# A change to a kernel

A Trainium2 kernel in raw Bass. Each change is traced through the code before it is run; then its result is given, and at the end why.

## The inputs

From the reference program:

~~~python
D_MODEL = 1024
BATCH = 1
SEQ = 512
DEPTH = 2
BLOCK_Q = 128
EPS = 1e-6
SB_HEADS = 8
SB_HEAD_DIM = 64
MLA_HEADS = 8
MLA_Q_LORA = 256
MLA_KV_LORA = 128
MLA_NOPE = 64
MLA_ROPE = 32
MLA_V = 64
ROPE_THETA = 10000.0
DSA_HEADS = 8
DSA_HEAD_DIM = 64
IDX_HEADS = 8
IDX_DIM = 32
TOPK_MAX = 256
REL_BUCKETS = 32
REL_MAX_DIST = 128
N_BRANCH = 3
BRANCH_WIDTH = 512
IN_SIZES = (SB_HEADS * SB_HEAD_DIM, SB_HEADS * SB_HEAD_DIM, SB_HEADS * SB_HEAD_DIM,
            MLA_Q_LORA, MLA_KV_LORA, MLA_ROPE,
            DSA_HEADS * DSA_HEAD_DIM, DSA_HEAD_DIM, DSA_HEAD_DIM,
            IDX_HEADS * IDX_DIM, IDX_DIM, IDX_HEADS,
            BRANCH_WIDTH, BRANCH_WIDTH, BRANCH_WIDTH,
            N_BRANCH * D_MODEL)
D_IN = sum(IN_SIZES)
kernel_name = 'hybrid_sb_mla_dsa_gated_block'
_gather_rows = jax.vmap(lambda a, i: a[i])
_drawn_inputs = setup_inputs
def setup_inputs(seed: int = 0) -> dict:
    key = jax.random.key(seed)
    ks = jax.random.split(key, 17)
    f32 = jnp.float32
    def nrm(k, shape, scale):
        return jax.random.normal(k, shape, f32) * scale
    def gain(k, shape):
        return 1.0 + 0.02 * jax.random.normal(k, shape, f32)
    x = jax.random.normal(ks[0], (BATCH, SEQ, D_MODEL), f32)
    offset = jax.random.randint(ks[1], (BATCH, 1), 0, 1024, dtype=jnp.int32)
    positions = offset + jnp.arange(SEQ, dtype=jnp.int32)[None, :]
    return {
        'x': x,
        'positions': positions,
        'norm_g': gain(ks[2], (DEPTH, D_MODEL)),
        'w_in': nrm(ks[3], (DEPTH, D_MODEL, D_IN), D_MODEL ** -0.5),
        'mla_q_norm_g': gain(ks[4], (DEPTH, MLA_Q_LORA)),
        'mla_kv_norm_g': gain(ks[5], (DEPTH, MLA_KV_LORA)),
        'mla_w_uq': nrm(ks[6], (DEPTH, MLA_Q_LORA, MLA_HEADS * (MLA_NOPE + MLA_ROPE)), MLA_Q_LORA ** -0.5),
        'mla_w_ukv': nrm(ks[7], (DEPTH, MLA_KV_LORA, MLA_HEADS * (MLA_NOPE + MLA_V)), MLA_KV_LORA ** -0.5),
        'mla_q_g': gain(ks[8], (DEPTH, MLA_NOPE + MLA_ROPE)),
        'mla_k_g': gain(ks[9], (DEPTH, MLA_NOPE + MLA_ROPE)),
        'dsa_q_g': gain(ks[10], (DEPTH, DSA_HEAD_DIM)),
        'dsa_k_g': gain(ks[11], (DEPTH, DSA_HEAD_DIM)),
        'rel_bias': nrm(ks[12], (REL_BUCKETS, DSA_HEADS), 0.5),
        'gate_b': nrm(ks[13], (DEPTH, N_BRANCH, D_MODEL), 0.02),
        'w_branch': nrm(ks[14], (DEPTH, N_BRANCH, BRANCH_WIDTH, D_MODEL), BRANCH_WIDTH ** -0.5),
        'w_out': nrm(ks[15], (DEPTH, D_MODEL, D_MODEL), D_MODEL ** -0.5),
    }
def setup_inputs(seed=0):
    import zlib
    import numpy as np
    out = dict(_drawn_inputs(seed))
    spreads = {}
    factors = {'norm_g': 3.956,
     'mla_q_norm_g': 8.0,
     'mla_kv_norm_g': 8.0,
     'mla_q_g': 8.0,
     'mla_k_g': 8.0,
     'dsa_q_g': 8.0,
     'dsa_k_g': 8.0,
     'gate_b': 8.0}
    for name, (base, spread) in spreads.items():
        noise = np.random.default_rng([zlib.crc32(name.encode()), seed]).standard_normal(out[name].shape)
        drawn = base * np.exp(spread * noise) if base else spread * noise
        out[name] = __import__('jax').numpy.asarray(drawn.astype(out[name].dtype))
    for name, factor in factors.items():
        out[name] = (out[name] * factor).astype(out[name].dtype)
    return out
~~~

## The kernel

This version passes the check below. Parts that the changes do not touch are left out, as marked.

~~~python
from contextlib import ExitStack
import math
import numpy as np
import concourse.bass as bass
from concourse import mybir
ALU = mybir.AluOpType
ACT = mybir.ActivationFunctionType
F32 = mybir.dt.float32
F32R = mybir.dt.float32r
BF16 = mybir.dt.bfloat16
I32 = mybir.dt.int32
AX_X = mybir.AxisListType.X
P = 128
D = 1024
S = 512
# ... lines 16 to 19 left out
HD = 64
# ... lines 21 to 29 left out
SIZES = dict(sa_q=512, sa_k=512, sa_v=512, c_q=Q_LORA, c_kv=KV_LORA, k_pe=ROPE, ds_q=512, ds_k=HD,
             ds_v=HD, ix_q=HEADS * IDX_DIM, ix_k=IDX_DIM, ix_w=HEADS, z=3 * BW, g=3 * D)
# ... lines 32 to 41 left out
STICK_SCALE = HD ** -0.5
# ... lines 43 to 52 left out
def constants():
# ... lines 54 to 57 left out
    ones = np.ones((P, P))
    per_head = (r[:, None] // HD == r[None, :] // HD) * 1.0
    first_qk = (r[:, None] < QK) * np.ones((P, P))
    big_eye = eye * -MASKED
    causal = np.where(r[None, :] > r[:, None], -1.0, 0.0)
    mats = np.concatenate([eye, suffix, all_later, ones, per_head, first_qk], 1)
# ... lines 64 to 75 left out
    return np.concatenate([mats, cols, big_eye, causal, take_hi, take_lo, take_k], 1).astype(np.float32)
N_MATS = 6
# ... lines 78 to 101 left out
FILL = ["c_kv", "sa_q2", "ds_k", "sa_q3", "sa_k2", "ds_q0", "sa_k3", "ds_q1", "c_q0", "c_q1", "ds_q2", "ds_q3"]
NORMED = [t for t in FILL if not t.startswith("sa")]
STEPS = N_STICK // 2
HALF_AT = {}
for _k in range(2 * len(FILL)):
    HALF_AT[2 * (_k // 3) + _k % 3 // 2, "abb"[_k % 3]] = (FILL[_k // 2], _k % 2)
DONE = {at: tile for at, (tile, part) in HALF_AT.items() if part}
NORM_AT = {at[0] + 1: tile for at, tile in DONE.items() if tile in NORMED}
EARLY = [tile for at, tile in DONE.items() if at[1] == "a" and tile in NORMED]
# ... lines 111 to 124 left out
    def tick(self, *event, by=1):
        self.n += by
        self.events[self.layer.l, event] = self.n
        return self.sem, by
    def also(self, *event):
        self.events[self.layer.l, event] = self.n
    def of(self, l, *event):
        return self.sem, self.known[self.name][l, event] if self.name in self.known else 1
    def at(self, *event):
        return self.of(self.layer.l, *event)
    def before(self, *event):
        return self.of(self.layer.l - 1, *event)
class Layer:
    l = 0
def build(nc, x, positions, norm_g, w_in, q_norm_g, kv_norm_g, w_uq, w_ukv, mla_q_g, mla_k_g,
          dsa_q_g, dsa_k_g, rel_bias, gate_b, w_branch, w_out, consts, out, bias_dram, known):
    signals = {}
    layer = Layer()
    ctx = ExitStack()
    with ctx:
        def signal(name):
            signals[name] = Signal(ctx.enter_context(nc.semaphore(name)), name, known, layer)
            return signals[name]
        arena_bytes = 207 * 1024
        arena_base = (nc.sbuf_base + 63) // 64 * 64
        ctx.enter_context(nc.sbuf_tensor("arena", [P, arena_bytes // 4], F32))
        base = arena_base
        cursor = [base]
        def place(name, shape, dt, at=None):
            size = int(np.prod(shape[1:])) * (2 if dt == BF16 else 4)
            size = (size + 31) // 32 * 32
            if at is None:
                at = cursor[0]
                cursor[0] += size
                assert cursor[0] <= base + arena_bytes, (name, cursor[0] - base)
            return nc.alloc_sbuf_tensor_at(name, shape, dt, offset=at), at + size
        def sb(name, shape, dt=F32):
            return place(name, shape, dt)[0]
        mats = sb("mats", [P, N_MATS * P + 4])
        eye, suffix_f, all_later_f, ones, per_head, first_qk = (
# ... lines 165 to 170 stand in the diff
        take = sb("take", [P, 3 * P], F32R)
        cos_sin = sb("cos_sin", [P, S])
        k_rope = sb("k_rope", [P, S])
        k_pe_sq = sb("k_pe_sq", [P, S])
        gains = sb("gains", [P, DEPTH, N_GAINS + 3 * KT])
        sp_tail_at = cursor[0]
        sp_tail = sb("sp_tail", [P, S], F32R)
        stat = sb("stat", [P, 64])
        x_sb = sb("x_sb", [P, ST, D])
        h_hi = sb("h_hi", [P, KT, S], F32R)
        h_lo = sb("h_lo", [P, KT, S], F32R)
        raw = sb("raw", [P, RAW, KT * SLAB])
        w_hi = sb("w_hi", [P, RING, KT * SLAB], F32R)
        w_lo = sb("w_lo", [P, RING, KT * SLAB], F32R)
        y_at = cursor[0]
        y = sb("y", [P, 8, S])
        u_at = cursor[0]
        ds_q = sb("ds_q", [P, 4, S])
        ds_k = sb("ds_k", [P, S])
        ds_v = sb("ds_v", [P, ST, HD])
        ix_w = sb("ix_w", [P, ST, HEADS])
        score = sb("score", [P, STRIPS])
        chosen_at = cursor[0]
        chosen = sb("chosen", [P, STRIPS], BF16)
        sa_q_at = cursor[0]
        sa_q = sb("sa_q", [P, 4, S])
        sa_k = sb("sa_k", [P, 4, S])
        sa_v_at = cursor[0]
        sa_v = sb("sa_v", [P, ST, BW])
        tile_bytes = S * 4
        q_head = place("q_head", [P, 2, S], F32, sa_q_at)[0]
        q_rs = place("q_rs", [P, S], F32, sa_q_at + 2 * tile_bytes)[0]
        kp_sq = place("kp_sq", [P, S], F32, sa_q_at + 3 * tile_bytes)[0]
        k_head = place("k_head", [P, K_RING, S], F32, sa_q_at + 4 * tile_bytes)[0]
        v_b = place("v_b", [P, ST, BW], F32, sa_v_at)[0]
        y_dsa = place("y_dsa", [P, 4, S], F32, sa_v_at)[0]
        lora_at = cursor[0]
        cq_hi = sb("cq_hi", [P, 2, S], F32R)
        cq_lo = sb("cq_lo", [P, 2, S], F32R)
        ckv_hi = sb("ckv_hi", [P, S], F32R)
        ckv_lo = sb("ckv_lo", [P, S], F32R)
# ... lines 212 to 219 stand in the diff
        tmp_at = cursor[0]
        soft3, at = place("soft", [P, 3, S], F32, tmp_at)
        sp_hi, at = place("sp_hi", [P, 2, STRIPS], F32R, at)
        gain_row = place("gain_row", [P, D], F32, at)[0]
        stick_a, end = place("stick_a", [P, 2, S], F32, at)
        probs, at = place("probs", [P, PR, S], F32, tmp_at)
        probs_even, at = place("probs_even", [P, STRIPS], F32, at)
        probs_odd, at = place("probs_odd", [P, ODD, S], F32, at)
        probs_dsa = place("probs_dsa", [P, 4, S], F32, tmp_at + PR * S * 4)[0]
        ix_q_hi, at = place("ix_q_hi", [P, 2, S], F32R, tmp_at)
        ix_q_lo, at = place("ix_q_lo", [P, 2, S], F32R, at)
        ix_k, at = place("ix_k_parts", [P, S], F32R, at)
        ix_relu, at = place("ix_relu", [P, 3, S], F32, at)
        ix_k_low, at = place("ix_k_low", [2 * IDX_DIM, S], F32R, at)
        assert at <= end, at - end
        ix_q = place("ix_q_parts", [P, HEADS, S], F32R, y_at)[0]
        soft4 = place("soft4", [P, S], F32, chosen_at)[0]
        soft = [soft3[:, 0, :], soft3[:, 1, :], soft3[:, 2, :], soft4[:, :]]
        sp_lo = place("sp_lo", [P, 4 * S], F32R, y_at + 4 * S * 4)[0]
# ... lines 239 to 243 left out
        assert cursor[0] <= base + arena_bytes, cursor[0] - base
        br_hi, at = place("br_hi", [P, 4, S], F32R, u_at)
        br_lo, at = place("br_lo", [P, 4, S], F32R, at)
        merged, at = place("merged", [P, KT, S], F32, at)
        assert at <= sa_v_at, (at, sa_v_at)
        gate, at = place("gate", [P, 4, S], F32, sa_v_at + 4 * S * 4)
        z_sig, at = place("z_sig", [P, 2, S], F32, at)
        m_lo, at = place("m_lo", [P, KT, S], F32R, at)
        assert at <= base + arena_bytes, at - base
# ... lines 253 to 256 left out
        pos_f, at = place("pos_f", [P, S], F32, norm_at)
        edge, at = place("edge", [P, P], F32, at)
        step_f, at = place("step_w", [P, 32], F32, at)
        prev_f, at = place("prev_w", [P, 32], F32, at)
        assert at <= norm_at + 2 * tile_bytes
        reach_v = place("reach_v", [P, 4, S], F32, sa_v_at)[0]
        reach_u = place("reach_u", [P, 4, S], F32, u_at)[0]
        reach_q = place("reach_q", [P, 2, S], F32, sa_q_at + 2 * tile_bytes)[0]
        reach_k = place("reach_k", [P, 2, S], F32, sa_q_at + 6 * tile_bytes)[0]
        bias_out = place("bias_out", [P, BIAS_OUT, S], F32, sa_v_at + 6 * S * 4)[0]
        ang = place("ang", [P, S], F32, lora_at)[0]
        turns = place("turns", [P, S], F32, lora_at + tile_bytes)[0]
        turned_by = place("turned_by", [P, S], F32, sp_tail_at)[0]
        take_f = place("take_f", [P, 5 * P], F32, sa_q_at + 4 * tile_bytes)[0]
        bank = [ctx.enter_context(nc.psum_tensor(f"bank{i}", [P, S], F32)) for i in range(8)]
        NORM, Y = 6, 7
        def out_bank(pair):
            return (NORM, Y)[pair % 2]
# ... lines 275 to 279 left out
        setup_dve = signal("setup_dve")
# ... lines 281 to 298 left out
        act_evac = signal("act_evac")
        dve_evac = signal("dve_evac")
        pool_work = signal("pool_work")
        norm_sum = signal("norm_sum")
# ... lines 303 to 350 left out
        def dbank(tile):
            if tile in ("ix_q1", "kp0"):
                return bank[2]
            if tile.startswith("kp"):
                return bank[TILE["qh0"] % 2]
            if tile.startswith("qh") and tile != "qh0":
                return bank[TILE["qh1"] % 2]
            i = TILE[tile] - FIRST_GATE
            return bank[TILE[tile] % 2] if i < 0 else bank[GATE_RING[i % 4]]
# ... lines 360 to 370 left out
        def reader(tile):
            if tile.startswith(("sa_q", "sa_k", "c_q0")):
# ... lines 373 to 380 left out
        def hslab(name, kt, a, b, hi=True, width=2 * P):
            t = w_hi if hi else w_lo
# ... lines 383 to 427 left out
        def rope_column(e, signal, i, g):
            column(e, signal, i, slice(0, QK), g)
            column(e, signal, i, slice(QK, QK + 16), g[:, NOPE + 16:QK])
            column(e, signal, i, slice(QK + 16, P), g[:, NOPE:NOPE + 16])
        block = ctx.enter_context(nc.Block())
        @block.sync
        def _(sp_eng):
            e = sp_eng
            layer.l = 0
            def pieces(name, l):
# ... lines 438 to 448 left out
                if name == "ckv_dsk":
                    return [cols(v256, 0, COL["c_kv"], P), cols(v256, P, COL["ds_k"], 2 * HD)]
# ... lines 451 to 457 left out
                if name == "ukv":
                    src = w_ukv[l].rearrange("p (h n) -> p h n", h=HEADS)
                    v = slot[:, 0:HEADS * P].rearrange("p (c h n) -> p c h n", c=2, h=HEADS)
                    return [(v[:, c, :, :], src[:, :, c * HD:c * HD + HD]) for c in range(2)]
# ... lines 462 to 473 left out
                elif name in ("ix_q", "c_q"):
# ... lines 475 to 478 left out
            def load(name):
# ... lines 480 to 483 left out
                elif l:
# ... lines 485 to 493 left out
            e.dma_start(mats[:, 0:P], consts[:, 0:P]).then_inc(*eye_in.tick(by=16))
# ... lines 495 to 501 left out
            e.dma_start(mats[:, P:], consts[:, P:N_MATS * P + 4]).then_inc(*consts_in.tick("mats", by=16))
            e.wait_ge(*setup_dve.at("steps_zero"))
# ... lines 504 to 514 left out
            def load_gains():
                with nc.allow_non_contiguous_dma(reason="one gain per partition, once"):
                    column(e, gains_in, 0, slice(0, P), kv_norm_g)
                    column(e, gains_in, 1, slice(0, P), q_norm_g[:, 0:P])
                    column(e, gains_in, 2, slice(0, P), q_norm_g[:, P:2 * P])
                    for i, g in ((5, dsa_q_g), (6, dsa_k_g)):
                        column(e, gains_in, i, slice(0, HD), g)
                        column(e, gains_in, i, slice(HD, P), g)
                    rope_column(e, gains_in, 3, mla_q_g)
                    rope_column(e, gains_in, 4, mla_k_g)
                    column(e, gains_in, 7, slice(HD, P), mla_k_g[:, 0:NOPE])
# ... lines 526 to 565 left out
        def last_use(name):
# ... lines 567 to 570 left out
            if name == "ckv_dsk":
                return dense, ("ds_k",)
# ... lines 573 to 587 left out
        def wait_ring_slot(e, name):
# ... lines 589 to 592 left out
            elif layer.l:
# ... lines 594 to 602 left out
        def split_lo(e, name, part=None):
# ... lines 604 to 606 left out
            e.tensor_tensor(w_lo[:, s % RING, a:b], raw[:, s % RAW, a:b],
                            w_hi[:, s % RING, a:b].bitcast(F32), ALU.subtract).then_inc(*lo_signal(name).tick(name))
# ... lines 609 to 638 left out
        def _(pe):
            layer.l = 0
            pe.wait_ge(*eye_in.at())
            def bias_groups(a, b):
                for G in range(a, b):
# ... lines 644 to 650 left out
                    for g in range(4 * G, 4 * G + 4):
                        r = slice(32 * (g % 4), 32 * (g % 4) + 32)
# ... lines 653 to 655 left out
            def turn(s):
                pe.wait_ge(*xn_ready.at(s))
                for j in range(2):
                    if s in SEQ[2:]:
                        pe.wait_ge(*h_lo_done.at(SEQ[SEQ.index(s) - 2], j))
                    elif layer.l and s == SEQ[1]:
# ... lines 662 to 668 left out
            for layer.l in range(DEPTH):
# ... lines 670 to 674 left out
                def tile_bank(tile):
                    if tile == "ix_q1":
                        return dbank(tile)
                    if tile == "kp0":
                        pe.wait_ge(*stick_prob.at(N_STICK - 3))
                        return dbank(tile)
# ... lines 681 to 683 left out
                    return dbank(tile)
# ... lines 685 to 691 left out
                def project(tile, name, a, m, width=2 * P, part=None, rows=slice(0, S)):
                    b = dbank(tile) if part == 1 or rows.stop <= S // 2 else tile_bank(tile)
# ... lines 694 to 696 left out
                first, second = slice(S // 2, S), slice(0, S // 2)
# ... lines 698 to 722 left out
                r = slice(IDX_DIM, 2 * IDX_DIM)
# ... lines 724 to 726 left out
                def take_heads(hs):
                    for h in hs:
                        r = slice(IDX_DIM * (h % 4), IDX_DIM * (h % 4) + IDX_DIM)
# ... lines 730 to 794 left out
                for j in range(2):
                    use(f"sa_v{j}")
                    for s in range(ST):
                        q = slice(s * P, (s + 1) * P)
# ... lines 799 to 811 left out
                place_of = {"c_kv": ("ckv_dsk", 0), "ds_k": ("ckv_dsk", P), "c_q0": ("c_q", 0), "c_q1": ("c_q", P)}
# ... lines 813 to 815 left out
                def norm(tile, weights, src, start=True, stop=True, k=P):
                    b = bank[3 if tile == LAST_NORM else NORM]
                    mm = pe.matmul(b[:, :], weights[0:k, :], src[0:k, :], start=start, stop=stop)
                    mm.then_inc(*norm_sum.tick(tile))
                def z_of(p):
                    for u, o, pair, kt, w in stick_units(p):
# ... lines 822 to 828 left out
                        r = slice(HD * o, HD * o + HD)
# ... lines 830 to 845 left out
                def pv_of(p):
                    for u, o, pair, kt, w in stick_units(p):
# ... lines 848 to 852 left out
                        pe.matmul(bank[Y][HD * o:HD * o + HD, kt * P:S], sa_v[:, kt, h * HD:(h + 1) * HD],
# ... lines 854 to 866 left out
                def values_b(s):
                    b = t_bank(s)
                    q = slice(s * P, (s + 1) * P)
# ... lines 870 to 882 left out
                def prep_k(p):
                    if p == 0:
                        use("ukv")
                    b = tile_bank(f"kp{p}")
                    two = slice(2 * p * NOPE, (2 * p + 2) * NOPE)
                    three(b[:, :], [(ukv[0][:, two], ukv[1][:, two], ckv_hi[:, :], ckv_lo[:, :])]
                          ).then_inc(*dense.tick(f"kp{p}"))
                def norm_q(h):
                    pe.wait_ge(*act_evac.at(f"qh{h}sq"))
                    if h >= 2:
                        pe.wait_ge(*act_evac.at(f"qh{h - 1}ln" if h % 2 else f"kp{h // 2}ln"))
                    norm(f"qh{h}", first_qk, q_sq if h else soft[0])
                def norm_k(p):
                    pe.wait_ge(*pool_work.at(f"kp{p}sq"))
                    pe.wait_ge(*act_evac.at(f"qh{2 * p - 1 if p else 0}ln"))
                    norm(f"kp{p}", per_head, kp_sq)
                def norm_tile(tile):
                    k = NORMED.index(tile)
                    if tile == "ds_q0":
                        pe.wait_ge(*dve_evac.at("ds_v"))
                    elif tile == LAST_NORM:
# ... lines 904 to 918 stand in the diff
                    if i == STEPS:
                        prep_q(0)
                    if i >= 2:
                        pv_of(i - 2)
                    if i == STEPS + 1:
                        values_b(0)
                        norm_k(0)
                    if NORM_AT.get(i) in EARLY:
                        norm_tile(NORM_AT[i])
                    fill(i, "a")
                    if 1 <= i <= STEPS:
                        suffix_of(i - 1)
                    if NORM_AT.get(i - 1) == "ds_k":
                        pe.wait_ge(*act_evac.at("ds_kln"))
                        pe.wait_ge(*dve_evac.at("ds_k"))
                        r = slice(HD, P)
                        for s in range(ST):
                            mm = pe.transpose(bank[NORM][:, s * HD:(s + 1) * HD], norm_out[r, s * P:(s + 1) * P], eye[r, r])
                        mm.then_inc(*norm_sum.tick("ds_v"))
                    if i == STEPS:
                        pe.wait_ge(*act_evac.at(NORMED[-2] + "ln"))
# ... lines 940 to 947 left out
                def s_of(u):
                    br, h, t = soft_units[u]
                    b, w = s_bank(u), P * (t + 1)
                    q = slice(t * P, (t + 1) * P)
                    if u >= N_MLA + 4:
                        pe.wait_ge(*row_max.at(u - 4))
                    elif u >= N_MLA + 2:
                        pe.wait_ge(*probs_exp.at(N_MLA - 2 if u % 2 else N_MLA - 1))
                    elif u >= N_MLA:
                        pass
                    elif u >= S_RING:
# ... lines 959 to 961 left out
                    if br == "mla":
                        if u == 1:
                            pe.wait_ge(*dve_evac.at("kh1"))
                        if t == 0:
                            pe.wait_ge(*dve_evac.at(f"qh{h}rope"))
                            pe.wait_ge(*pool_work.at(f"kh{h}rope"))
# ... lines 968 to 971 left out
                    else:
# ... lines 973 to 975 left out
                        r = slice(HD * (h % 2), HD * (h % 2) + HD)
                        pe.matmul(b[:, 0:w], ds_q[r, h // 2, q], ds_k[r, 0:w], start=True, stop=True)
# ... lines 978 to 993 left out
                def av_of(odd):
# ... lines 995 to 1000 left out
                    for k in range(t + 1):
                        for u in (odd - ST, odd):
                            hh = soft_units[u][1]
                            v = v_b[:, k, hh * HD:(hh + 1) * HD]
                            r = slice(HD * (hh % 2), HD * (hh % 2) + HD)
# ... lines 1006 to 1009 left out
                def values_of(j):
# ... lines 1011 to 1017 left out
                    for k in range(t + 1):
                        for u, o, h, t in dsa_units(j):
                            mm = pe.matmul(bank[out_bank(h // 2)][HD * o:HD * o + HD, t * P:(t + 1) * P], ds_v[:, k, :],
# ... lines 1021 to 1096 left out
                for c in range(2):
                    for j, rows in ((0, SEQ), (1, SEQ)) if c == 0 else ((0, SEQ[:2]), (1, SEQ[:2]), (0, SEQ[2:]), (1, SEQ[2:])):
                        use(f"out{c}_{j}")
                        if c == 0:
                            pe.wait_ge(*merge.at("lo", 4 * j + 3))
                        for s in rows:
# ... lines 1103 to 1109 left out
                            elif j == 0 and s < 2:
                                pe.wait_ge(*up_gated.at(ups - 2 + s))
                            elif j == 0:
                                pe.wait_ge(*gate_sig.at("g2_7"))
                            q = slice(s * P, (s + 1) * P)
# ... lines 1115 to 1120 left out
        def _(e):
            layer.l = 0
            def stats_of(s):
                sq, ln, rs = (stat[:, i + s:i + s + 1] for i in (0, 4, 8))
                e.wait_ge(*(x_new.before(1, s) if layer.l else x_in[s].at()))
                e.activation(x_sq[:, :], x_sb[:, s, :], ACT.Square, accum_out=sq).then_inc(*x_stat.tick("sq", s))
                e.wait_ge(*x_stat.at("sq", s))
                e.activation(ln, sq, ACT.Ln, bias=stat[:, 60:61], scale=1.0 / D).then_inc(*x_stat.tick("ln", s))
# ... lines 1129 to 1143 left out
            e.wait_ge(*setup_dve.at("c0"))
# ... lines 1145 to 1154 left out
            for layer.l in range(DEPTH):
                gain = gains[:, layer.l, :]
                def hi(s, part=None):
                    split_hi(e, SLABS[s], part)
                e.wait_ge(*dense.at("k_pe"))
                e.activation(k_pe_sq[0:32, :], dbank("k_pe")[64:96, :], ACT.Square).then_inc(*act_evac.tick("k_pe low"))
                e.activation(k_pe_sq[64:96, :], dbank("k_pe")[64:96, :], ACT.Square).then_inc(*act_evac.tick("k_pe"))
                if layer.l == 0:
                    e.copy(k_rope[64:P, :], dbank("k_pe")[64:P, :]).then_inc(*act_evac.tick("k_pe raw"))
                    bias_copies(0, 2)
                hi(2)
                def copy_sa(part, j):
                    e.wait_ge(*dense.at(f"{part}{j}"))
                    dst = sa_q if part == "sa_q" else sa_k
                    e.copy(dst[:, j, :], dbank(f"{part}{j}")[:, :]).then_inc(*act_evac.tick(f"{part}{j}"))
# ... lines 1170 to 1177 left out
                if layer.l == 0:
                    bias_copies(2, G_AT["ix_q1"][1])
                    hi(3)
# ... lines 1181 to 1188 left out
                    hi(4)
# ... lines 1190 to 1196 left out
                    hi(5)
# ... lines 1198 to 1206 left out
                    hi(6)
                    index_relus(5, 3, 4)
                else:
                    copy_parts(e, 0)
                    hi(3)
# ... lines 1212 to 1219 left out
                    hi(4)
# ... lines 1221 to 1225 left out
                if layer.l:
                    hi(5)
                    hi(6)
# ... lines 1229 to 1231 left out
                hi(7)
                def rs_of(tile, n, dst, scale=1.0):
                    e.wait_ge(*norm_sum.at(tile))
                    e.activation(dst, bank[3 if tile == LAST_NORM else NORM][:, :], ACT.Ln, bias=stat[:, 60:61], scale=1.0 / n
                                 ).then_inc(*act_evac.tick(tile + "ln"))
                    e.wait_ge(*act_evac.at(tile + "ln"))
                    b = 0.0 if scale == 1.0 else stat[:, 61:62] if scale == HD ** -0.5 else stat[:, 62:63]
                    e.activation(dst, dst, ACT.Exp, scale=-0.5, bias=b).then_inc(*act_evac.tick(tile + "rs"))
                def sq_q(h):
                    e.wait_ge(*dense.at(f"qh{h}"))
                    if h:
                        e.wait_ge(*norm_sum.at(f"qh{h - 1}"))
                        e.wait_ge(*norm_sum.at(LAST_NORM))
                    else:
                        e.wait_ge(*sp_split.at(N_STICK - 4))
                    e.activation(q_sq[:, :] if h else soft[0], dbank(f"qh{h}")[:, :], ACT.Square
                                 ).then_inc(*act_evac.tick(f"qh{h}sq"))
                def sq_k(p):
                    e.wait_ge(*dense.at(f"kp{p}"))
                    if p:
                        e.wait_ge(*norm_sum.at(f"kp{p - 1}"))
                    e.activation(kp_sq[:, :], dbank(f"kp{p}")[:, :], ACT.Square).then_inc(*act_evac.tick(f"kp{p}sq"))
# ... lines 1254 to 1257 left out
                def rs_k(p):
                    if p == 0:
                        e.wait_ge(*dve_evac.at(NORMED[-2]))
                    else:
                        e.wait_ge(*dve_evac.at(f"kh{2 * p - 1}"))
                        e.wait_ge(*pool_work.at(f"kh{2 * p - 1}rope"))
# ... lines 1264 to 1279 left out
                def stick_probs(p, head=None):
                    for u, o, pair, kt, w in stick_units(p):
                        if head not in (None, o):
                            continue
                        e.wait_ge(*stick_sum.at(u))
                        if p:
                            e.wait_ge(*pv_done.at("stick", u - 2))
                        e.activation(stick_a[:, o, 0:w], bank[2 + u % 4][:, 0:w], ACT.Exp, scale=STICK_SCALE
                                     ).then_inc(*stick_prob.tick(u))
                def tile_done(tile):
                    if tile is None:
                        return
                    if tile not in NORMED:
                        copy_sa(tile[:-1], int(tile[-1]))
                        return
                    if tile == "ds_q2":
                        e.wait_ge(*dve_evac.at("c_q1lo"))
                    e.wait_ge(*dense.at(tile))
                    k = NORMED.index(tile)
                    if k:
# ... lines 1300 to 1305 stand in the diff
                    if i in SPLIT_AT:
                        split_hi(e, SPLIT_AT[i], part)
                def norm_scale(tile):
                    if tile == "c_q0":
                        return
                    k = NORMED.index(tile)
                    if tile == LAST_NORM:
                        rs_of(tile, HD, soft[1], HD ** -0.5)
                        return
                    if k:
                        prev = NORMED[k - 1] if NORMED[k - 1] != "c_q0" else NORMED[k - 2]
                        e.wait_ge(*dve_evac.at(prev))
                    n = {"c_kv": KV_LORA, "c_q1": Q_LORA}.get(tile, HD)
                    rs_of(tile, n, norm_rs[:, :], HD ** -0.5 if tile.startswith("ds_q") else 1.0)
                for i in range(STEPS):
                    tile_done(DONE.get((i - 1, "b")))
                    if i == CQ_SPLIT:
                        for c in range(2):
                            e.wait_ge(*dve_evac.at(f"c_q{c}"))
# ... lines 1325 to 1336 left out
                    tile_done(DONE.get((i, "a")))
                    if NORM_AT.get(i) in EARLY and i < STEPS - 1:
# ... lines 1339 to 1346 left out
                    if i == 2:
                        e.wait_ge(*dve_evac.at("c_kv"))
# ... lines 1349 to 1424 left out
                for n in range(3):
                    for m in range(4):
# ... lines 1427 to 1430 left out
                        e.activation(z_sig[:, m % 2, :], dbank(f"z{n}_{m}")[:, :], ACT.Sigmoid).then_inc(*gate_sig.tick("z", n, m))
                        if m % 2:
                            hi(nxt)
# ... lines 1434 to 1437 left out
                    for half in range(2):
                        for m in range(4):
# ... lines 1440 to 1444 left out
                            e.activation(gate[:, m, :], dbank(f"g{n}_{mm}")[:, :], ACT.Sigmoid,
                                         bias=gain[:, N_GAINS + g:N_GAINS + 1 + g]).then_inc(*gate_sig.tick(f"g{n}_{mm}"))
                            if m % 2:
                                hi(nxt)
# ... lines 1449 to 1453 left out
                        if nxt < NS:
                            hi(nxt)
                            nxt += 1
                e.preload_act_table_set("natural_log_exp_and_others")
                while nxt < NS:
                    hi(nxt)
                    nxt += 1
                if layer.l < DEPTH - 1:
# ... lines 1462 to 1464 left out
                    hi(0)
# ... lines 1466 to 1468 left out
                    hi(1)
# ... lines 1470 to 1474 left out
        def _(e):
            layer.l = 0
            def xn_of(s):
                stats, mine = x_stat, dve_stat
                sq, r0, v, t, r = (stat[:, i + s:i + s + 1] for i in (0, 8, 24, 28, 12))
                e.wait_ge(*stats.at("rs", s))
                e.tensor_scalar(v, sq, 1.0 / D, EPS, ALU.mult, ALU.add).then_inc(*mine.tick("rms v", s))
# ... lines 1482 to 1492 left out
            def h_lo_of(s):
                for j in range(2):
                    e.wait_ge(*h_hi_done.at(s, j))
                    cols = (slice(None), slice(4 * j, 4 * j + 4), slice(s * P, (s + 1) * P))
                    e.tensor_tensor(h_lo[cols], turn_bank(s, j)[:, :].rearrange("p (k q) -> p k q", k=4),
                                    h_hi[cols].bitcast(F32), ALU.subtract).then_inc(*h_lo_done.tick(s, j))
            e.memset(step_f[:, :], 0.0).then_inc(*setup_dve.tick("z0"))
            e.memset(prev_f[:, :], 0.0).then_inc(*setup_dve.tick("steps_zero"))
            e.memset(k_pe_sq[:, :], 0.0).then_inc(*setup_dve.tick("k_pe zero"))
            e.memset(stat[:, 60:61], EPS).then_inc(*setup_dve.tick("c0"))
            e.memset(stat[:, 61:62], math.log(HD ** -0.5)).then_inc(*setup_dve.tick("c1"))
            e.memset(stat[:, 62:63], math.log(QK ** -0.5)).then_inc(*setup_dve.tick("c2"))
            hi_rows = slice(64, P)
# ... lines 1506 to 1515 left out
            e.tensor_copy(pos_f[:, :], pos_i[:, :]).then_inc(*setup_dve.tick("pos"))
            e.tensor_tensor(step_f[:, :], step_f[:, :], prev_f[:, :], ALU.subtract).then_inc(*setup_dve.tick("steps"))
            e.wait_ge(*setup_dve.at("steps"))
            e.wait_ge(*consts_in.at("mats"))
            for qq in range(4):
                r = slice(32 * qq, 32 * qq + 32)
                e.tensor_scalar(edge[r, :], pos_f[r, qq:S:4], thr[r, :], None, ALU.subtract).then_inc(*setup_dve.tick("edge", qq))
            e.wait_ge(*setup_dve.at("edge", 3))
            e.wait_ge(*take_in.at())
            e.tensor_copy(take[:, :], take_f[:, 2 * P:5 * P]).then_inc(*setup_dve.tick("take"))
            e.tensor_copy(big_eye[:, :], take_f[:, 0:P]).then_inc(*setup_dve.tick("be"))
            e.tensor_copy(causal[:, :], take_f[:, P:2 * P]).then_inc(*setup_dve.tick("ca"))
            reaches(e, 0, 3)
            for layer.l in range(DEPTH):
                gain = gains[:, layer.l, :]
                def ix_q_parts(j):
                    e.wait_ge(*dense.at(f"ix_q{j}"))
                    e.tensor_copy(ix_q_hi[:, j, :], dbank(f"ix_q{j}")[:, :]).then_inc(*dve_evac.tick(f"ix_q{j}hi"))
                    e.wait_ge(*dve_evac.at(f"ix_q{j}hi"))
                    e.tensor_tensor(ix_q_lo[:, j, :], dbank(f"ix_q{j}")[:, :], ix_q_hi[:, j, :].bitcast(F32), ALU.subtract
                                    ).then_inc(*dve_evac.tick(f"ix_q{j}"))
                def first_rope_products():
                    rows, low_rows = slice(64, 96), slice(96, P)
                    e.wait_ge(*cos_done.at("sin"))
                    e.wait_ge(*gains_in.at("b", DEPTH - 1, 2))
                    e.tensor_scalar(cos_sin[64:P, :], ang[64:P, :], sign[64:P, :], None, ALU.mult).then_inc(*setup_dve.tick("cs"))
                    e.wait_ge(*setup_dve.at("cs"))
# ... lines 1543 to 1546 left out
                def first_rope_sums():
                    rows, low_rows = slice(64, 96), slice(96, P)
# ... lines 1549 to 1554 left out
                top, low = slice(0, IDX_DIM), slice(IDX_DIM, 2 * IDX_DIM)
                if layer.l == 0:
                    reaches(e, 3, 4)
                e.tensor_copy(ix_k_low[top, :], dbank("k_pe")[top, :]).then_inc(*dve_evac.tick("ix_k hi"))
                e.tensor_scalar(norm_out[low, :], dbank("k_pe")[low, :], HEADS ** -0.5, None, ALU.mult
                                ).then_inc(*dve_evac.tick("ix_w rows"))
                e.wait_ge(*dve_evac.at("ix_k hi"))
                if layer.l == 0:
                    e.wait_ge(*act_evac.at("k_pe raw"))
                e.tensor_tensor(ix_k_low[low, :], dbank("k_pe")[top, :], ix_k_low[top, :].bitcast(F32), ALU.subtract
# ... lines 1565 to 1573 left out
                else:
                    split_lo(e, SLABS[2])
                    e.wait_ge(*act_evac.at("k_pe"))
                    b = dbank("k_pe")
# ... lines 1578 to 1580 left out
                                           ALU.mult, ALU.mult).then_inc(*dve_evac.tick("k_pe"))
                e.wait_ge(*ix_taken.at("weights"))
                e.tensor_copy(ix_w[:, :, :], bank[WEIGHTS][:, 0:ST * IDX_DIM].rearrange("p (s n) -> p s n", s=ST)[:, :, 0:HEADS]
                              ).then_inc(*dve_evac.tick("ix_w"))
                e.tensor_copy(ix_k[:, :], bank[5][:, :]).then_inc(*dve_evac.tick("ix_k parts"))
                if layer.l:
                    ix_q_parts(0)
                    ix_q_parts(1)
                    copy_parts(e, 1)
                    copy_parts(e, 3)
                else:
                    reaches(e, G_AT["sa_q0a"][0], G_AT["sa_q0b"][1] + 1)
                    copy_parts(e, 1)
                    split_lo(e, SLABS[3])
                    reaches(e, G_AT["sa_q1a"][0] + 1, G_AT["sa_q1a"][1] + 1)
                    copy_parts(e, 3)
                    reaches(e, G_AT["sa_q1b"][0] + 1, G_AT["sa_q1b"][1] + 1)
                    copy_parts(e, 5)
                    reaches(e, G_AT["sa_k0a"][0] + 1, G_AT["sa_k0a"][1] + 1)
# ... lines 1600 to 1605 stand in the diff
                        split_lo(e, SLABS[5])
                    if layer.l == 0 and u == 16:
                        first_rope_products()
                    if layer.l == 0 and u == 20:
                        first_rope_sums()
                    if layer.l == 0 and u == 23:
                        split_lo(e, SLABS[6])
                    if layer.l and u in (8, 12):
                        copy_parts(e, 5 if u == 8 else 7)
                    if layer.l and u in (4, 14):
                        split_lo(e, SLABS[3 if u == 4 else 4])
                    if layer.l and u == 16:
                        e.wait_ge(*dve_evac.at("k_pe"))
                        e.tensor_tensor(k_rope[96:P, :], k_rope[64:96, :], norm_out[64:96, :], ALU.add).then_inc(*dve_evac.tick("kr1"))
                        e.tensor_tensor(k_rope[64:96, :], k_rope[64:96, :], norm_out[64:96, :], ALU.add).then_inc(*dve_evac.tick("kr"))
                        e.wait_ge(*dve_evac.at("kr"))
                        e.tensor_copy(k_rope[0:64, :], k_rope[64:P, :]).then_inc(*dve_evac.tick("kr low"))
                    w = P * (t + 1)
                    dst, src, wt = score[:, OFF[t]:OFF[t] + w], ix_relu[:, u % 3, 0:w], ix_w[:, t, h:h + 1]
# ... lines 1625 to 1647 left out
                gain_of = {"c_kv": 0, "ds_k": 6, "c_q0": 1, "c_q1": 2}
                def normed(tile, dst, rs):
                    g = gain_of.get(tile, 5)
                    src = dst if tile == "c_q0" else dbank(tile)[:, :]
                    e.scalar_tensor_tensor(dst, src, gain[:, g:g + 1], rs, ALU.mult, ALU.mult).then_inc(*dve_evac.tick(tile))
                def head_q(h):
# ... lines 1654 to 1656 left out
                    e.scalar_tensor_tensor(q_head[:, h % 2, :], dbank(f"qh{h}")[:, :], gain[:, 3:4], q_rs[:, :],
# ... lines 1658 to 1661 left out
                def head_k(h):
# ... lines 1663 to 1665 left out
                    r, g = (slice(0, NOPE), 4) if h % 2 == 0 else (slice(HD, P), 7)
                    e.scalar_tensor_tensor(k_head[0:NOPE, h % K_RING, :], dbank(f"kp{h // 2}")[r, :], gain[r, g:g + 1],
# ... lines 1668 to 1681 left out
                def rest(p):
                    for u, o, pair, kt, w in stick_units(p):
                        e.wait_ge(*sp_rounded.at(u))
                        e.tensor_tensor(lo_strip(o, kt, w), soft[u % 4][:, 0:w],
                                        sp_hi[:, o, SOFF[kt]:SOFF[kt] + w].bitcast(F32), ALU.subtract).then_inc(*sp_split.tick(u))
# ... lines 1687 to 1689 left out
                def norm_product(tile):
                    if tile == "c_q0":
                        return
                    e.wait_ge(*act_evac.at(tile + "rs"))
                    if tile == "c_kv":
                        normed(tile, norm_out[:, :], norm_rs[:, :])
                    elif tile == "ds_k":
                        top, low, b = slice(0, HD), slice(HD, P), dbank(tile)
                        e.scalar_tensor_tensor(ds_k[top, :], b[top, :], gain[top, 6:7], norm_rs[top, :], ALU.mult, ALU.mult
                                               ).then_inc(*dve_evac.tick("ds_k even"))
                        e.scalar_tensor_tensor(ds_k[low, :], b[top, :], gain[top, 6:7], norm_rs[top, :], ALU.mult, ALU.mult
                                               ).then_inc(*dve_evac.tick("ds_k odd"))
                        e.wait_ge(*pool_work.at("ckv_lo"))
                        e.tensor_copy(norm_out[low, :], b[low, :]).then_inc(*dve_evac.tick("ds_k"))
                    elif tile == "c_q1":
                        normed("c_q0", cq_out[0][:, :], norm_rs[:, :])
                        normed("c_q1", cq_out[1][:, :], norm_rs[:, :])
# ... lines 1707 to 1711 left out
                for i in range(STEPS):
# ... lines 1713 to 1716 left out
                    if i == CQ_SPLIT:
                        for c in range(2):
                            e.wait_ge(*act_evac.at(f"cq_hi{c}"))
                            e.tensor_tensor(cq_lo[:, c, :], cq_out[c][:, :], cq_hi[:, c, :].bitcast(F32), ALU.subtract
                                            ).then_inc(*dve_evac.tick(f"c_q{c}lo"))
# ... lines 1722 to 1726 left out
                    if NORM_AT.get(i) in EARLY:
# ... lines 1728 to 1732 left out
                    if NORM_AT.get(i - 1) == "ds_k":
                        e.wait_ge(*norm_sum.at("ds_v"))
                        e.tensor_copy(ds_v[:, :, :], bank[NORM][:, 0:ST * HD].rearrange("p (s n) -> p s n", s=ST)
# ... lines 1736 to 1760 left out
                for i in range(N_MLA):
# ... lines 1762 to 1772 left out
                    elif i < N_MLA - 1:
                        tt = i - (N_MLA - ST) + 1
                        r = slice(OFF[tt], OFF[tt] + P * (tt + 1))
                        e.wait_ge(*topk.at("replace", TOPK // 8 - 1, tt))
                        e.tensor_scalar(chosen[:, r], score[:, r], TAKEN, 1.0, ALU.is_equal, ALU.subtract
# ... lines 1778 to 1809 left out
                for n in range(3):
                    for m in range(4):
# ... lines 1812 to 1815 left out
                        e.tensor_tensor(zs, zs, dbank(tile)[:, :], ALU.mult).then_inc(*branch.tick(tile + "z"))
# ... lines 1817 to 1823 left out
                        e.tensor_tensor(br_lo[:, m, :], yt, br_hi[:, m, :].bitcast(F32), ALU.subtract
                                        ).then_inc(*branch.tick(tile + "lo"))
# ... lines 1826 to 1828 left out
                    for half in range(2):
# ... lines 1830 to 1849 left out
                        if n == 2:
                            for m in range(4 * half, 4 * half + 4):
                                e.wait_ge(*merged_hi.at(m))
                                e.tensor_tensor(m_lo[:, m, :], merged[:, m, :], m_hi[:, m, :].bitcast(F32), ALU.subtract
                                                ).then_inc(*merge.tick("lo", m))
# ... lines 1855 to 1882 left out
        def _(e):
            layer.l = 0
            hi_rows = slice(64, P)
            def angles(e):
# ... lines 1887 to 1908 left out
                e.tensor_scalar(turns[hi_rows, :], turns[hi_rows, :], magic, 1.0, ALU.subtract, ALU.mult).then_inc(*angle_step.tick("t3"))
# ... lines 1910 to 1913 left out
                    e.wait_ge(*angle_step.at("by", i))
                    e.tensor_tensor(ang[hi_rows, :], ang[hi_rows, :], turned_by[hi_rows, :], ALU.add
                                    ).then_inc(*angle_step.tick("r", i))
                    e.wait_ge(*angle_step.at("r", i))
                e.tensor_scalar(ang[hi_rows, :], ang[hi_rows, :], phase[hi_rows, :], 1.0, ALU.add, ALU.mult).then_inc(*angle_step.tick("r3"))
                step("r3")
                e.tensor_scalar(turns[hi_rows, :], ang[hi_rows, :], 3.1415925, -3.1415925, ALU.min, ALU.max
                                ).then_inc(*angle_step.tick("angle"))
                step("angle")
            split_lo(e, SLABS[0])
            e.wait_ge(*setup_dve.at("edge", 3))
            reaches(e, 0, GROUPS, pool=True)
            angles(e)
            for layer.l in range(DEPTH):
                def lo(s):
                    split_lo(e, SLABS[s])
                n_ix = 3 * HEADS
                for t in range(1, ST):
                    e.wait_ge(*score_sum.at(n_ix - 4 + t))
# ... lines 1933 to 1938 stand in the diff
                        e.wait_ge(*stick_prob.at(u))
# ... lines 1940 to 1945 stand in the diff
                        for u, o, pair, kt, w in stick_units(i):
                            d = soft[u % 4][:, 0:P]
# ... lines 1948 to 1953 stand in the diff
                        e.wait_ge(*act_evac.at("ckv_hi"))
                        e.tensor_tensor(ckv_lo[:, :], norm_out[:, :], ckv_hi[:, :].bitcast(F32), ALU.subtract
                                        ).then_inc(*pool_work.tick("ckv_lo"))
                def rope_k(h):
                    r = slice(0, 64) if h % 2 == 0 else slice(64, P)
                    e.wait_ge(*act_evac.at(f"kp{h // 2}rs"))
                    if h >= K_RING:
                        e.wait_ge(*logits.at(4 * (h - K_RING) + 3))
                    e.tensor_tensor(k_head[64:P, h % K_RING, :], k_rope[r, :], k_rs[r, :], ALU.mult
                                    ).then_inc(*pool_work.tick(f"kh{h}rope"))
                    e.wait_ge(*pool_work.at(f"kh{h}rope"))
                def squares_k(p):
                    e.wait_ge(*act_evac.at(f"kp{p}sq"))
                    e.tensor_tensor(kp_sq[:, :], kp_sq[:, :], k_pe_sq[:, :], ALU.add).then_inc(*pool_work.tick(f"kp{p}sq"))
                    e.wait_ge(*pool_work.at(f"kp{p}sq"))
                e.wait_ge(*prob_masked.at(N_STICK - 1))
                squares_k(0)
                rope_k(0)
                rope_k(1)
# ... lines 1973 to 1988 left out
                if layer.l < DEPTH - 1:
                    layer.l += 1
                    lo(0)
# ... lines 1992 to 2010 left out
~~~

## The check

Each version is built for the chip and then run in the instruction-level simulator with its race detector on. The run must end, and the outputs must be finite and agree with the reference within bounds. A version can fail by a data race, a semaphore race, a deadlock, NaN or inf, wrong values, a read of memory that it has not written, or a refusal by the build. The simulator fills memory that was never written with NaN and refuses most reads of bytes that still belong to an earlier tile.

## Change 1, to the kernel above

~~~diff
--- before.py
+++ after.py
@@ -165,6 +165,8 @@
             mats[:, i * P:(i + 1) * P] for i in range(N_MATS))
         sums_r = place("sums_r", [P, 2 * P], F32R, base + P * 4)[0]
         suffix, all_later = sums_r[:, 0:P], sums_r[:, P:2 * P]
+        norm_w = place("norm_w", [P, 2 * P], F32R, base + 3 * P * 4)[0]
+        ones_r, per_head_r = norm_w[:, 0:P], norm_w[:, P:2 * P]
         thr, inv_freq, phase, sign = (mats[:, N_MATS * P + i:N_MATS * P + i + 1] for i in range(4))
         big_eye = sb("big_eye", [P, P], BF16)
         causal = sb("causal", [P, P], BF16)
@@ -212,8 +214,10 @@
         bias = place("bias", [P, 2, STRIPS], F32, lora_at)[0]
         norm_at = cursor[0]
         norm_sq = sb("norm_sq", [P, S])
+        sq_lo = place("sq_lo", [P, S], F32R, norm_at)[0]
         norm_rs = sb("norm_rs", [P, S])
         norm_out = sb("norm_out", [P, S])
+        sq_hi = place("sq_hi", [P, S], F32R, lora_at + 3 * tile_bytes)[0]
         cq_out = [norm_out, norm_sq]
         q_sq, k_rs = norm_sq, norm_rs
         LAST_NORM = FILL[-1]
@@ -904,15 +908,16 @@
                         pe.wait_ge(*stick_prob.at(N_STICK - 3))
                     elif k and tile != "c_q1":
                         pe.wait_ge(*act_evac.at(NORMED[k - 1] + "ln"))
-                    pe.wait_ge(*act_evac.at(tile + "sq"))
-                    if tile == "c_q0":
-                        norm(tile, ones, norm_sq, True, False)
-                    elif tile == "c_q1":
-                        norm(tile, ones, norm_sq, False, True)
-                    elif tile == "ds_k":
-                        norm(tile, ones, norm_sq, k=HD)
-                    else:
-                        norm(tile, ones if tile == "c_kv" else per_head, norm_sq)
+                    if tile in NORMED[-2:]:
+                        pe.wait_ge(*act_evac.at(tile + "sq"))
+                        norm(tile, per_head, norm_sq)
+                        return
+                    pe.wait_ge(*pool_work.at(tile + "lo"))
+                    w = ones_r if tile.startswith("c_") or tile == "ds_k" else per_head_r
+                    r = slice(0, HD if tile == "ds_k" else P)
+                    b = bank[NORM][:, :]
+                    pe.matmul(b, w[r, :], sq_hi[r, :], start=tile != "c_q1", stop=False)
+                    pe.matmul(b, w[r, :], sq_lo[r, :], start=False, stop=tile != "c_q0").then_inc(*norm_sum.tick(tile))
                 for i in range(STEPS + 2):
                     if i < STEPS:
                         z_of(i)
@@ -1300,6 +1305,8 @@
                         e.wait_ge(*norm_sum.at(NORMED[k - 1]))
                     r = slice(0, HD if tile == "ds_k" else P)
                     e.activation(norm_sq[r, :], dbank(tile)[r, :], ACT.Square).then_inc(*act_evac.tick(tile + "sq"))
+                    if tile not in NORMED[-2:]:
+                        e.activation(sq_hi[r, :], dbank(tile)[r, :], ACT.Square).then_inc(*act_evac.tick(tile + "hi"))
                     if tile == "c_q0":
                         e.copy(cq_out[0][:, :], dbank(tile)[:, :]).then_inc(*act_evac.tick(tile))
                 def split_part(i, part):
@@ -1600,6 +1607,7 @@
                     copy_parts(e, 7)
                     reaches(e, G_AT["sa_k0b"][0] + 1, GROUPS)
                     split_lo(e, SLABS[4])
+                    e.tensor_copy(norm_w[:, :], mats[:, 3 * P:5 * P]).then_inc(*setup_dve.tick("norms"))
                     e.tensor_copy(sums_r[:, :], mats[:, P:3 * P]).then_inc(*setup_dve.tick("sums"))
                 for u, (h, t) in enumerate(INDEX_UNITS):
                     if layer.l == 0 and u == 0:
@@ -1933,6 +1941,12 @@
                     d = score[:, OFF[t] + P * t:OFF[t] + P * (t + 1)]
                     e.affine_select(out=d, in_=d, pattern=[[-1, P]], compare_op=ALU.is_ge, fill=MASKED, base=0,
                                     channel_multiplier=1).then_inc(*score_masked.tick(t))
+                def squares_low(tile):
+                    if tile in NORMED[:-2]:
+                        r = slice(0, HD if tile == "ds_k" else P)
+                        e.wait_ge(*act_evac.at(tile + "hi"))
+                        e.tensor_tensor(sq_lo[r, :], norm_sq[r, :], sq_hi[r, :].bitcast(F32), ALU.subtract
+                                        ).then_inc(*pool_work.tick(tile + "lo"))
                 def mask_probs(p):
                     for u, o, pair, kt, w in stick_units(p):
                         d = stick_a[:, o, 0:P]
@@ -1940,6 +1954,7 @@
                         e.affine_select(out=d, in_=d, pattern=[[1, P]], compare_op=ALU.is_gt, fill=0.0, base=0,
                                         channel_multiplier=-1).then_inc(*prob_masked.tick(u))
                 for i in range(STEPS + 1):
+                    squares_low(DONE.get((i - 1, "b")))
                     if i % ST == 1:
                         mask_probs(i - 1)
                     if i < STEPS:
@@ -1948,6 +1963,7 @@
                             e.wait_ge(*stick_sp.at(u))
                             e.affine_select(out=d, in_=d, pattern=[[1, P]], compare_op=ALU.is_gt, fill=0.0, base=0,
                                             channel_multiplier=-1).then_inc(*sp_masked.tick(u))
+                    squares_low(DONE.get((i, "a")))
                     if i and i % ST != 1:
                         mask_probs(i - 1)
                     if i == 2:
~~~

### Trace

1. Hunks, in order.
   - H1: `norm_w`, F32R [P, 256] at `base + 3*P*4`, over `mats` columns 384..639.
   - H2: `sq_lo` over `norm_sq`; `sq_hi` at `lora_at + 3*tile_bytes`.
   - H3: `norm_tile` (PE): six tiles use two F32R matmuls each into `bank[NORM]`; the last two stay on `norm`.
   - H4: ACT adds a second Square into `sq_hi`, ticking `tile + "hi"`.
   - H5: DVE copies `mats[:, 3P:5P]` to `norm_w`, ticking `setup_dve` "norms".
   - H6 to H8: Pool gains `squares_low`, ticking `pool_work` `tile + "lo"`, at two places per step.

2. H1 bytes. `mats` is the first `sb`, so it starts at `base`. Each matrix takes 512 B per partition in the order eye, suffix, all_later, ones, per_head, first_qk. Offset 1536 is ones and 2048 is per_head. `norm_w` spans 1536..2559, and `sums_r` spans 512..1535, so they are disjoint. The copy is in place at equal addresses, and 0.0 and 1.0 survive rounding. Later F32 reads of `per_head` (`norm_k`, ds_q2, ds_q3) therefore see the same values.

3. Is `norm_w` written before PE reads it? DVE waits `consts_in.at("mats")` during setup, then writes `norm_w` before its loop over `INDEX_UNITS`. Pool waits `score_sum.at(n_ix - 4 + t)`, which DVE raises in that loop, before any `squares_low`. PE then waits `pool_work.at(tile + "lo")`. The skill's PSUM page gives VectorE a strict FIFO. The chain DVE, Pool, PE thus orders the write before the read, without relying on an unseen wait for "sums".

4. Schedule. `N_STICK` is taken as 32, four strips for each of eight heads, so STEPS = 16. Completions are c_kv (0,b), ds_k (3,b), ds_q0 (7,b), ds_q1 (10,a), c_q0 (11,b), c_q1 (12,b), ds_q2 (14,a), ds_q3 (15,b). NORMED is c_kv, ds_k, ds_q0, ds_q1, c_q0, c_q1, ds_q2, ds_q3, and `NORMED[:-2]` and `NORMED[-2:]` partition it. Pool makes the low parts at i = 1, 4, 8, 10, 12, 13. A `None` from `DONE.get` is not in the list. Each PE wait has exactly one producer.

5. First trip, c_kv. ACT at i=1 writes `norm_sq`, then `sq_hi`. Pool waits "c_kvhi"; ACT is FIFO, so that value covers the "sq" write too. Pool writes `sq_lo = norm_sq - sq_hi` at exactly the addresses it reads, elementwise. PE waits "c_kvlo" and reads both parts. The removed wait on `tile + "sq"` is covered by this chain.

6. Overwrite by the next tile. At ds_k, ACT first executes `e.wait_ge(*norm_sum.at(NORMED[k - 1]))`, ticked by PE's second matmul. MATMULs complete in program order by the skill's TensorE page, so both reads are finished, and the Pool read came before them. The same holds for k=2..5.

7. c_q0 and c_q1. Flags are c_q0: start True/stop False, then False/False; c_q1: False/False, then False/True. Four matmuls form one sum, with one clear of the written bits. `norm_sum` for c_q0 is ticked mid-group, as it was before; it releases `norm_sq` and `sq_hi`.

8. `cq_out[1]` is `norm_sq`, aliasing `sq_lo`. DVE writes it in `normed("c_q1", ...)` after "c_q1rs", which follows `norm_sum` c_q1. PE is done with `sq_lo` by then.

9. `sq_hi` is tile 3 of the lora area: cq_hi 0-1, cq_lo 2-3, ckv_hi 4, ckv_lo 5. It equals `cq_lo[:, 1, :]` and leaves ckv alone. That slice is written at CQ_SPLIT after `act_evac.at("cq_hi1")`, itself after DVE "c_q1", rs, and `norm_sum` c_q1. ds_q2 and ds_q3 come when `cq_lo` holds live data, and precisely these two skip `sq_hi`. ds_q2 still waits "c_q1lo" before rewriting `norm_sq`.

10. Other owners of tile 3. `bias` is 2 * 1280 * 4 = 10240 B, tiles 0-4, used in the attention after the lora data; layer 1's c_kv comes after layer 0's merges and outputs. `ang` and `turns` take only tiles 0-1. `bias_out` begins at `sa_v_at` + 6 tiles = lora tile 2, so with two or more slots it covers tile 3 in layer 0. Can ACT's first `sq_hi` write, at i=1, meet a DMA still reading the slot? Both ACT bias copies and this write are on one queue, but the DMA's completion wait is in lines left out. The printed lines show neither that wait's presence nor its absence before i=1; this stays unproved.

11. PSUM readers. The second Square reads `dbank(tile)`. DVE's products wait for "rs", later on ACT. For c_q0 the bank is released by the copy's tick, which follows both Squares. Neither consumer is released before the new read. Shapes agree: ds_k uses 64 rows in weights and both moving parts.

12. Deadlock. Pool's `squares_low` at the head of step i follows Pool step i-1, which includes `mask_probs(i-2)`. PE already runs `pv_of(i - 2)` in step i before its norm, so it needed that masking anyway. At i=13 `squares_low("c_q1")` stands before `mask_probs(12)`, which needs PE's `suffix_of(12)` of step 13. At i=10, ds_q1's dense half is filled by PE at (10,a), before `suffix_of(9)`, and in `tile_done` itself ACT waits, besides that half, only `norm_sum` ds_q0 from step 8. Pool reaches `mask_probs(9)` afterwards, needed by PE at step 11. No cycle appears.

13. Legality and values. Pool touches SBUF only. Both matmul operands are F32R, and their producers (DVE copy, ACT Square, Pool subtract) write through F32R tensors. hi + lo restores the square closely. Weights keep their old meaning: ones for c_* and 64-row ds_k, per_head for ds_q. No arena space is added.

14. Weighing. Lifetimes, flags, queue order and weights close on printed lines. The riskiest access is ACT's `sq_hi` write: against `cq_lo` it closes by the `cq_hi1` wait and the `NORMED[-2:]` exclusion, while against layer 0's `bias_out` store it depends on an unseen wait. The forecast is a pass, with a data race at that store as the remaining danger.

Verdict before the run: it passes the check (chance of passing: 73 in 100).

### Result

The version read memory that it had not written, or went out of bounds.

~~~text
RuntimeError: Attempt to read data for sbuf tensor mats_49 (id: 7) accessed memory that's potentially conflicting with
  - norm_w_51 (line 160, 
~~~

## Trying a fix

The message refuses a read through `mats_49` (id 7) of bytes now held by `norm_w_51`; "line 160" belongs to `norm_w`, and the rest is cut. `norm_w` covers `mats` columns 384 to 639. DVE's copy ticking "norms" gives those bytes to `norm_w`, but `per_head` is still a view of columns 512 to 639 of `mats`. `norm_tile` passes it for ds_q2 and ds_q3, and `norm_k` passes it later. Equal values, as in step 2 of the trace, do not change the owner. H1 and H5 set this off. While `norm_w` lies over these bytes of `mats`, reads of them after the copy must name `norm_w`. Rebinding `per_head`, and `ones` beside it, to F32 views of `norm_w` mends every such reader at once, including `norm_k`, and keeps plain F32 matmuls there.

~~~diff
--- before.py
+++ after.py
@@ -168,4 +168,5 @@
         norm_w = place("norm_w", [P, 2 * P], F32R, base + 3 * P * 4)[0]
         ones_r, per_head_r = norm_w[:, 0:P], norm_w[:, P:2 * P]
+        ones, per_head = ones_r.bitcast(F32), per_head_r.bitcast(F32)
         thr, inv_freq, phase, sign = (mats[:, N_MATS * P + i:N_MATS * P + i + 1] for i in range(4))
         big_eye = sb("big_eye", [P, P], BF16)
~~~

Every printed use of `per_head` comes after the "norms" copy and now reads through its owner, with the same 0.0 and 1.0 bits. The copy still reads `mats` before it writes the same bytes. No space or count changes. A left-out use of `ones` before the copy would now read, under the name `norm_w`, bytes that still belong to `mats`, which is unlikely. A hidden second fault remains possible, chiefly the `sq_hi` write against the `bias_out` store. A pass is more likely than not. Chance of passing: 72 in 100.

The patched version passed the check.

The run confirms that no read is refused once `per_head` names `norm_w`. The patch only quiets the check: the addresses, bits and order of the program stay the same, so it gives up no overlap and no part of the change. It was not run on a chip. Rebinding `ones` is a precaution: no printed line reads it as F32 after the copy, and calling an earlier left-out use unlikely was a guess.

## Why change 1 failed

The check states the rule that decides the case: the simulator refuses most reads of bytes that still belong to an earlier tile, and the last tensor to write the bytes is their owner here, whatever they hold.

Before the change, `ones` and `per_head` were read under the name through which they had been loaded. The same in-place pattern already passed for `sums_r` over `mats` columns P to 3P; no printed line reads `suffix_f` or `all_later_f` after that copy.

On a chip this overlap should do no harm (not run): `ones` and `per_head` hold only 0.0 and 1.0, the same bits after rounding, at the same addresses. Only the checker objects.

The trace in hindsight. Step 2 went wrong. It found the very overlap and the very later readers: "Later F32 reads of `per_head` (`norm_k`, ds_q2, ds_q3) therefore see the same values." It assumed that equal bits close the matter and never asked under which name the bytes were last written. The check's stated refusal of "bytes that still belong to an earlier tile" called for that question. Step 14 repeats the error when it says that the weights close on printed lines and calls the `sq_hi` write the riskiest access.

Step 3 cites strict FIFO as settling the order of the `norm_w` write. The Trainium skill's page on VectorE says that queue order does not make a result visible to the next operation. No printed wait names "norms", but DVE's own `e.wait_ge(*setup_dve.at("cs"))` waits for a later count of the same semaphore, before the `score_sum` signals that Pool waits for, and the patched version keeps that order.

The danger kept open in steps 10 and 14, `sq_hi` against a `bias_out` store, is in the patched version too, at the same addresses. The simulator reported no race there.

To carry over. When a change writes bytes under a second tensor name, as with a rounded copy over its source, list every read through the old name that follows that write with no new write through the old name between them. Identical bits do not satisfy a checker that tracks which tensor last wrote the bytes.
